# A change to a kernel

A Trainium2 kernel in raw Bass. Each change is traced through the code before it is run; then its result is given, and at the end why.

## The inputs

From the reference program:

~~~python
D_MODEL = 1024
BATCH = 1
SEQ = 512
DEPTH = 2
DEC_BATCH = 8
DEC_SEQ = 4
PAST_LEN = 4096
PAGE_SIZE = 128
POOL_WIDTH = 256
POOL_WINDOWS = (2, 4, 8, 16)
POOL_GROUPS = 4
POOL_GROUP_DIM = POOL_WIDTH // POOL_GROUPS
POOL_HIST = max(POOL_WINDOWS) - 1
CONV_WIDTH = 256
CONV_K = 31
CONV_HIST = CONV_K - 1
N_HEADS = 8
QK_NOPE = 64
QK_ROPE = 32
V_HEAD = 64
Q_LORA = 192
KV_LORA = 128
ROPE_BASE = 10000.0
Q_BLOCK = 128
SCONV_WIDTH = 256
SCONV_K = 3
SCONV_HIST = SCONV_K - 1
N_BRANCH = 4
IN_COLS = POOL_WIDTH + 2 * CONV_WIDTH + Q_LORA + KV_LORA + QK_ROPE + 3 * SCONV_WIDTH + N_BRANCH * D_MODEL
N_GROUPS = 4
EXPERTS_PER_GROUP = 4
N_EXPERTS = N_GROUPS * EXPERTS_PER_GROUP
TOP_K = 2
D_FF_EXPERT = 256
ALPHA = (2 * DEPTH) ** 0.25
BETA = (8 * DEPTH) ** -0.25
LN_EPS = 1e-5
RMS_EPS = 1e-6
kernel_name = 'hybrid_pool_conv_mla_shortconv_hmoe_step'
~~~

## The kernel

This version passes the check below. Parts that the changes do not touch are left out, as marked.

~~~python
from contextlib import ExitStack
import concourse.bass as bass
from concourse import mybir
ALU = mybir.AluOpType
ACT = mybir.ActivationFunctionType
AX = mybir.AxisListType
F32 = mybir.dt.float32
I32 = mybir.dt.int32
P = 128
D = 1024
KD = D // P
SEQ = 512
DB = 8
DS = 4
HP = SEQ // 2
HS = DB * DS // 2
HN = HP + HS
N = 2 * HN
DEPTH = 2
# ... lines 20 to 26 left out
NB = 4
NG, EPG, NE, FF = 4, 4, 16, 256
# ... lines 29 to 37 left out
SLOTS = 7
# ... lines 39 to 48 left out
def due(k, sem, n):
    return sem, k.base.get(sem.num, 0) + n
# ... lines 51 to 53 left out
    def step(self, ins):
        ins.then_inc(self.sem, 1)
        self.n += 1
# ... lines 57 to 59 left out
def slot_ready(k, pe, pos):
    fills = sum(p % SLOTS == pos % SLOTS and p not in POS_SKIP for p in range(pos + 1)) + (pos % SLOTS == POS_QK)
    pe.wait_ge(*due(k, k.w_in[pos % SLOTS], 16 * fills))
def slot(k, pos, tiles, width):
    return k.ring[:, pos % SLOTS, 0:tiles * width].rearrange("p (k n) -> p k n", k=tiles)
def fill(k, sp, pos, tiles, width, src):
    before = [p for p in range(pos) if p not in POS_SKIP]
    last = [n for n, p in enumerate(before) if p % SLOTS == pos % SLOTS]
    if last:
        sp.wait_ge(*due(k, k.w_free, last[-1] + 1))
    sp.dma_start(slot(k, pos, tiles, width), src).then_inc(k.w_in[pos % SLOTS], 16)
# ... lines 71 to 73 left out
POS_BRANCH = 8 + len(POS_SKIP)
# ... lines 75 to 82 left out
TOKENS = [(i * P, min(P, N - i * P)) for i in range(5)]
# ... lines 84 to 92 left out
def load_start(k):
    nc = k.nc
    @nc_block(nc)
    def _(block):
        @block.sync
        def _(sp):
            for i in range(4):
                sp.dma_start(k.xin[:, i, :], k.d["x_prompt"][0, i * P:(i + 1) * P, :]).then_inc(k.s_x[i], 16)
            for h in range(2):
                sp.dma_start(k.xins[0:HS, h, :],
                             k.d["x_sample"][4 * h:4 * h + 4].rearrange("b t d -> (b t) d")).then_inc(k.s_x[4], 16)
            first_inputs(k, sp, 0)
        @block.scalar
        def _(act):
            act.dma_start(k.ident[:], k.d["c_ident"]).then_inc(k.z_out, 16)
# ... lines 108 to 112 left out
            act.dma_start(k.pages[:], pt.broadcast_to([P, DB * NPAGE])).then_inc(k.s_const, 16)
            act.wait_ge(*due(k, k.s_set, 9))
# ... lines 115 to 121 left out
        def _(pool):
            for i, (t, v) in enumerate(((k.ones, 1.0), (k.eps[:, 0:1], LN_EPS), (k.eps[:, 1:2], RMS_EPS),
                                        (k.poolw, 0.0))):
                pool.memset(t if i in (1, 2) else t[:], v).then_inc(k.s_set, 1)
            pool.memset(k.valid[:, 0:4], 1.0).then_inc(k.s_set, 1)
            pool.memset(k.valid[:, 4:5], 0.0).then_inc(k.s_set, 1)
            pool.memset(k.bits[:, 0:1], 7).then_inc(k.s_set, 1)
            pool.memset(k.bits[:, 1:2], P - 1).then_inc(k.s_set, 1)
            pool.wait_ge(*due(k, k.s_set, 8))
            pool.memset(k.rotrep[:], 0.0).then_inc(k.s_set, 1)
            for n, t in enumerate((k.wuqn, k.wuqr)):
                pool.wait_ge(*due(k, k.s_set, 9 + n))
                pool.memset(t[QL - P:P, 1], 0.0).then_inc(k.s_set, 1)
            pool.wait_ge(*due(k, k.s_set, 11))
# ... lines 136 to 148 stand in the diff
            for u in range(8):
                pe.wait_ge(*due(k, k.s_x[u // 2], 16))
                for j in range(4):
                    f = 4 * (u % 2) + j
                    t = nc.tensor.transpose(k.ps[:, u, j * P:(j + 1) * P], k.xin[:, u // 2, f * P:(f + 1) * P], k.ident[:])
                t.then_inc(k.s_xt, 1)
            pe.wait_ge(*due(k, k.s_x[4], 32))
# ... lines 156 to 198 left out
def projection(k, sp, l, pos):
    w, c = A_WIDTH[pos], A_COLUMN[pos]
    src = rows(k.d["w_in"], l, KD)
    if pos == POS_QK:
        both = slot(k, pos, KD, w + ROPE)
        sp.dma_start(both[:, :, 0:w], src[:, :, c:c + w]).then_inc(k.w_in[pos], 16)
# ... lines 205 to 210 stand in the diff
    for g in range(2):
# ... lines 212 to 218 stand in the diff
    @nc_block(nc)
    def _(block):
        @block.sync
        def _(sp):
            one = bass.ds(l, 1)
# ... lines 224 to 229 stand in the diff
                sp.dma_start(k.wuqr[0:r, t].rearrange("p (h n) -> p h n", h=NH), src[:, :, NOPE:NOPE + ROPE]).then_inc(k.s_prm2, 16)
            sp.dma_start(k.wuk[:], d["w_uk"][one].rearrange("a p h n -> (a p) (h n)")).then_inc(k.s_prm2, 16)
            sp.dma_start(k.wuv[:], d["w_uv"][one].rearrange("a p h n -> (a p) (h n)")).then_inc(k.s_prm2, 16)
            for g in range(NG):
                o = 64 * (g % 2)
                sp.dma_start(k.poolw[o:o + 64, g // 2, o:o + 64], d["pool_w"][one, g].rearrange("a p n -> (a p) n")).then_inc(k.s_prm2, 16)
            sp.dma_start(k.router[:, :, 0:NG], rows(d["router_g"], l, KD)).then_inc(k.s_prm2, 16)
            sp.dma_start(k.router[:, :, NG:NG + NE], rows(d["router_e"], l, KD)).then_inc(k.s_prm2, 16)
            sp.dma_start(k.rbias[:, 0:NG], d["router_g_b"][one].broadcast_to([P, NG])).then_inc(k.s_prm2, 16)
            sp.dma_start(k.rbias[:, NG:NG + NE], d["router_e_b"][one].broadcast_to([P, NE])).then_inc(k.s_prm2, 16)
            sp.dma_start(d["new_pool_sample"][one, :, 0:POOLH - DS], d["state_pool"][one, :, DS:POOLH]).then_inc(k.s_kept, 16)
            sp.dma_start(d["new_conv_sample"][one, :, 0:CONVH - DS], d["state_conv"][one, :, DS:CONVH]).then_inc(k.s_kept, 16)
            projection(k, sp, l, SLOTS)
        @block.scalar
        def _(act):
            one = bass.ds(l, 1)
            for n, (dst, name, pat) in enumerate((
# ... lines 247 to 253 stand in the diff
            for c in range(2):
                act.dma_start(k.cw[:, c, :], d["conv_w"][one, :, c * P:(c + 1) * P].rearrange("a k p -> p (a k)")).then_inc(k.s_prm, 16)
                act.dma_start(k.sw[:, c, :], d["sconv_w"][one, :, c * P:(c + 1) * P].rearrange("a k p -> p (a k)")).then_inc(k.s_prm, 16)
# ... lines 257 to 263 left out
            for u, (name, c, pos) in enumerate(A_UNITS):
# ... lines 265 to 268 left out
                if name == "pool":
                    nc.scalar.copy(k.up_p[:, c, POOLH:POOLH + SEQ].rearrange("p (h n) -> p h n", h=2), prompt(src))
                    nc.scalar.copy(k.kcat[:, 0, c], src[:, :, HP:HN])
                    done(nc.scalar.copy(k.up_s[:, c].rearrange("p (h b) t -> p h b t", h=2)[:, :, :, POOLH:POOLH + DS], sample(src)))
                elif name == "b":
                    done(nc.scalar.activation(k.gb[:, c], src, ACT.Sigmoid))
# ... lines 275 to 281 stand in the diff
                    if c == 1:
                        last = nc.scalar.copy(k.qa[r:m, c], src[r:m])
                    done(last)
                elif name == "kva":
                    nc.scalar.activation(k.sqk[:], src, ACT.Square)
                    done(nc.scalar.copy(k.kva[:, 0], src))
# ... lines 288 to 309 left out
        def _(pe):
            pe.wait_ge(*due(k, k.s_hist, 64))
# ... lines 312 to 357 left out
        def _(dve):
            ch = Chain(k, dve, k.a_chain)
            v = nc.vector
            if l:
                v.tensor_scalar(k.idx[:], k.idx[:], float(k.n_pool * PAGE // 8), None, ALU.add).then_inc(k.s_idx, 1)
                v.tensor_scalar(k.wrow[:], k.wrow[:], float(NE * P), None, ALU.add).then_inc(k.s_idx, 1)
# ... lines 364 to 367 left out
            for c in range(2):
                for src, sums, view, t in ((k.up_p[:, c], k.wp, prompt, POOLH + SEQ), (k.up_s[:, c], k.ws, sample, POOLH + DS)):
                    last, step, i = src, 1, 0
                    for _ in range((2, 4)[c]):
# ... lines 372 to 376 left out
                        keep = {(0, 0): 0, (0, 1): 64, (1, 2): 0, (1, 3): 64}.get((c, i))
# ... lines 378 to 390 left out
                        last, step, i = out, 2 * step, i + 1
            dve.wait_ge(*due(k, k.a_evac, 7))
            for c in range(2):
                ch.step(v.tensor_tensor(k.glu_p[:, c, CONVH:].rearrange("p (h n) -> p h n", h=2), prompt(k.ga[:, c]), prompt(k.gb[:, c]), ALU.mult))
# ... lines 395 to 401 stand in the diff
            for tap in range(CONVK):
                for c in range(2):
                    for src, dst in zip(windows(k.glu_p, k.glu_s, c, tap), (prompt(k.y[:, c]), sample(k.y[:, c]))):
                        if tap == 0:
                            ch.step(v.tensor_scalar(dst, src, k.cw[:, c, 0:1], k.prm[:, 34 + c:35 + c], ALU.mult, ALU.add))
# ... lines 407 to 415 left out
            v.tensor_copy(k.stat[:, 0:1], k.prm[:, 32:33]).then_inc(k.a_done, 1)
# ... lines 417 to 426 left out
STEPS = 8
# ... lines 428 to 443 left out
def attend(k, l):
    nc, d, ps = k.nc, k.d, k.ps
# ... lines 446 to 454 left out
    def _(block):
        @block.sync
        def _(sp):
            one = bass.ds(l, 1)
            sp.dma_start(d["new_pool_prompt"][one, 0].rearrange("a t c -> (a t) c"), k.tail[0:POOLH, 0, :]).then_inc(k.s_out, 16)
            sp.dma_start(d["new_conv_prompt"][one, 0].rearrange("a t c -> (a t) c"), k.tail[0:CONVH, 1, :]).then_inc(k.s_out, 16)
            sp.dma_start(d["new_sconv_prompt"][one, 0].rearrange("a t c -> (a t) c"), k.tail[0:SCH, 2, :]).then_inc(k.s_out, 16)
            for b in range(DB):
                h, r = b // 4, DS * (b % 4)
                for s, (out, a, z) in enumerate(((d["new_pool_sample"], POOLH - DS, POOLH), (d["new_conv_sample"], CONVH - DS, CONVH))):
                    sp.dma_start(out[one, b, a:z].rearrange("a t c -> (a t) c"), k.stail[r:r + DS, s, h, :]).then_inc(k.s_out, 16)
                sp.dma_start(d["new_sconv_sample"][one, b].rearrange("a t c -> (a t) c"), k.stail[r + DS - SCH:r + DS, 2, h, :]).then_inc(k.s_out, 16)
            sp.wait_ge(*due(k, k.b_A, b_taken("A", B_AT["ckvn"] + 1)))
            sp.wait_ge(*due(k, k.b_D, b_taken("D", B_AT["krn"] + 1)))
            for dst, full, part, w in ((d["new_ckv_prompt"], k.ckvn, None, KVL), (d["new_krope_prompt"], k.krn, None, ROPE)):
                for i in range(4):
                    sp.dma_start(dst[one, 0, i * P:(i + 1) * P].rearrange("a t c -> (a t) c"), full[:, i, :]).then_inc(k.s_out, 16)
            for dst, part in ((d["new_ckv_sample"], k.ckvs), (d["new_krope_sample"], k.krs)):
                for h in range(2):
                    sp.dma_start(dst[one, 4 * h:4 * h + 4].rearrange("a b t c -> (a b t) c"), part[0:HS, h, :]).then_inc(k.s_out, 16)
# ... lines 475 to 494 left out
        def _(act):
            s = nc.scalar
            def take(name):
                act.wait_ge(*due(k, k.b_mm, B_AT[name] + 1))
# ... lines 499 to 524 left out
            for c in range(2):
                s.activation(k.bb[:, c], k.yc[:, c], ACT.Silu, scale=k.prm[:, 36 + c:37 + c], bias=k.prm[:, 38 + c:39 + c]).then_inc(k.b_sq, 1)
# ... lines 527 to 539 left out
            for i in range(TURNS + 2):
                if i < TURNS:
# ... lines 542 to 544 left out
                    for e in range(2):
                        s.activation(k.prob[:, i % 3, e, 0:width(i)], ps[:, S + 2 * (i % 2) + e, 0:width(i)], ACT.Exp, bias=k.nm[:, i, e:e + 1],
                                     scale=k.rqp[:, i // 4:i // 4 + 1], accum_out=k.sm[:, i, e:e + 1]).then_inc(k.c_exp, 1)
                j = i - 2
                if j >= 0:
                    if j >= 1:
                        act.wait_ge(*due(k, k.c_v, j))
                    for e in range(2):
                        act.wait_ge(*due(k, k.c_t, 2 * j + e + 1))
                        s.copy(k.probT[:, e, 0:width(j)], ps[:, T + e, 0:width(j)]).then_inc(k.c_pt, 1)
        @block.vector
        def _(dve):
            ch = Chain(k, dve, k.b_chD)
            v = nc.vector
            def take(name):
                dve.wait_ge(*due(k, k.b_mm, B_AT[name] + 1))
            def taken(ins):
                ins.then_inc(k.b_D, 1)
            def flat(t):
# ... lines 564 to 586 left out
            v.scalar_tensor_tensor(k.ckvT[:], k.kva[:, 0], k.prm[:, 42:43], k.rk[:], ALU.mult, ALU.mult).then_inc(k.b_ckv, 1)
# ... lines 588 to 607 left out
            for t in range(2):
                turned = (k.t1, k.t2)[t]
# ... lines 610 to 631 left out
            def block_out(qb):
# ... lines 633 to 639 left out
                v.tensor_tensor(k.oq[:, qb % 2].rearrange("p (n c) -> p n c", c=VH), ps[:, O + qb % 2, :].rearrange("p (n c) -> p n c", c=VH),
                                k.rs[:, n:n + 4].rearrange("p i e -> p (i e)")[:, :, None].broadcast_to([P, NH, VH]), ALU.mult).then_inc(k.c_on, 1)
# ... lines 642 to 661 left out
        def _(pe):
# ... lines 663 to 678 left out
            pe.wait_ge(*due(k, k.s_prm2, 16 * 14))
# ... lines 680 to 786 left out
def attend_sample(k, l):
    nc, ps = k.nc, k.ps
# ... lines 789 to 792 left out
    def _(block):
        @block.sync
        def _(sp):
            for x in k.prompt_sems:
# ... lines 797 to 822 left out
        def _(pe):
# ... lines 824 to 840 left out
            def scores(u):
# ... lines 842 to 844 left out
                half = u // STEPS
# ... lines 846 to 867 left out
            def finish(h):
                pe.wait_ge(*due(k, k.d_fin, h + 1))
                m.transpose(ps[:, MISC, 0:P], k.outs[:, h, :], k.ident[:]).then_inc(k.d_ft, 1)
# ... lines 871 to 899 left out
        def _(act):
            s = nc.scalar
            act.wait_ge(*due(k, k.d_m, 2))
            for h in range(2):
                s.activation(k.pn[:, h, :], k.sn[:, h, :], ACT.Exp, bias=k.nmx[:, h, 0:1], scale=SCALE, accum_out=k.sums[:, h, 0:1]).then_inc(k.d_pn, 1)
            def keep(u):
                for b in (0, 2):
                    act.wait_ge(*due(k, k.d_kt, 4 * u + b + 1))
                    if u >= 2:
                        act.wait_ge(*due(k, k.d_s, u - 1))
                    s.copy(k.kT[:, u % 2, b, :], ps[:, 0, :]).then_inc(k.d_kcA, 1)
            keep(0)
            for u in range(UNITS):
# ... lines 913 to 918 left out
                s.activation(k.fade[:, h, i:i + 1], k.mxs[:, h, i:i + 1], ACT.Exp, bias=k.nmx[:, h, i + 1:i + 2], scale=SCALE).then_inc(k.d_fade, 1)
# ... lines 920 to 924 left out
                s.copy(k.pT[:, u % 2].rearrange("p j n -> p (j n)"), ps[:, PT, :]).then_inc(k.d_ptc, 1)
        @block.vector
        def _(dve):
# ... lines 928 to 940 left out
            def keep(u):
                dve.wait_ge(*due(k, k.d_krt, u + 1))
                if u >= 2:
                    dve.wait_ge(*due(k, k.d_s, u - 1))
                v.tensor_copy(k.krT[:, u % 2], ps[:, KR, :]).then_inc(k.d_krc, 1)
                for b in (1, 3):
                    dve.wait_ge(*due(k, k.d_kt, 4 * u + b + 1))
                    v.tensor_copy(k.kT[:, u % 2, b, :], ps[:, 1, :]).then_inc(k.d_kcD, 1)
# ... lines 949 to 989 left out
def fill_branch(k, l, sp, mp, b):
    d, tiles = k.d, BRANCH_TILES[b]
    pos = POS_BRANCH + 2 * (NB * mp + b)
# ... lines 993 to 996 left out
def merge(k, l):
    nc, d, ps = k.nc, k.d, k.ps
# ... lines 999 to 1016 left out
    def _(block):
# ... lines 1018 to 1092 left out
        def _(act):
            s = nc.scalar
            act.wait_ge(*due(k, k.e_cm, 1))
            s.copy(k.cc[:, :, :, HP:HN], ps[:, 7, 0:P].rearrange("p (i h n) -> p i h n", i=4, h=2)).then_inc(k.e_c, 1)
            for n in range(len(units)):
# ... lines 1098 to 1101 left out
                s.copy(p1, A).then_inc(k.e_k, 1)
# ... lines 1103 to 1105 left out
                s.copy(u2, A).then_inc(k.e_k, 1)
# ... lines 1107 to 1109 left out
                s.copy(u3, A).then_inc(k.e_k, 1)
# ... lines 1111 to 1168 left out
CAP = 96
QUAD = 32
SPILL = 64
MORE = 16
FIXED = NE * CAP // P
TILES = FIXED + MORE * SPILL // P
# ... lines 1175 to 1185 left out
    for half in range(2):
# ... lines 1187 to 1189 left out
def norm_shift(dve, v, k, ch, s, i, r):
    dve.wait_ge(*due(k, s.sd, i + 1))
    ch.step(v.reciprocal(k.rn[0:r, i, 0:1], k.rn[0:r, i, 0:1]))
    ch.settle()
    v.scalar_tensor_tensor(k.rn[0:r, i, 1:2], k.mv[0:r, i, 0:1], -1.0, k.rn[0:r, i, 0:1], ALU.mult, ALU.mult).then_inc(s.rs, 1)
# ... lines 1195 to 1204 stand in the diff
    merged = k.merged.rearrange("p f h n -> p f (h n)")
    M = TILES
    last = l == DEPTH - 1
# ... lines 1208 to 1222 left out
    def _(block):
        @block.sync
        def _(sp):
            one = bass.ds(l, 1)
            sp.wait_ge(*due(k, k.s_out, 16 * (3 + 3 * DB + 8 + 4)))
            sp.wait_ge(*due(k, k.s_kept, 32))
            sp.wait_ge(*due(k, k.s_rows, 16 * 4))
            for i, (c, r) in enumerate(TOKENS):
                sp.dma_start(k.x1[0:r, i, :], k.x_rows[c:c + r]).then_inc(k.m_res, 16)
            if l:
                for n, name in enumerate(("ln2_g", "ln2_b")):
                    sp.dma_start(k.lnq[:, n, :], d[name][bass.ds(l - 1, 1)].broadcast_to([P, D])).then_inc(k.m_ln2, 16)
            for n, name in enumerate(("ln1_g", "ln1_b")):
                sp.dma_start(k.lnp[:, n, :], d[name][one].broadcast_to([P, D])).then_inc(k.m_ln, 16)
# ... lines 1237 to 1246 left out
            sp.wait_ge(*due(k, k.m_wo, 5))
            if l:
                sp.wait_ge(*due(k, n2.p, 2 * 5))
# ... lines 1250 to 1252 left out
            sp.wait_ge(*due(k, n1.x, 5))
            if last:
                for n, name in enumerate(("ln2_g", "ln2_b")):
                    sp.dma_start(k.lnp[:, n, :], d[name][one].broadcast_to([P, D])).then_inc(k.m_ln2, 16)
# ... lines 1257 to 1268 left out
            else:
                for i, (c, r) in enumerate(TOKENS):
                    if i < 4:
                        sp.wait_ge(*due(k, n2.x, i + 1))
                    else:
                        sp.wait_ge(*due(k, k.m_y, 1))
                    for lo, hi, dst in Y_OF[i]:
                        sp.dma_start(dst(d), k.x1[lo:hi, i, :]).then_inc(k.z_out, 16)
                sp.wait_ge(*due(k, k.z_out, 16 * (1 + sum(len(x) for x in Y_OF))))
        @block.gpsimd
        def _(pool):
            if l:
                pool.wait_ge(*due(k, k.m_ln2, 16 * 2))
                pool.wait_ge(*due(k, k.m_res, 16 * 5))
                for i, (c, r) in enumerate(TOKENS):
                    x = k.x1[0:r, i, :]
                    nc.gpsimd.tensor_tensor(x, x, k.lnq[0:r, 0, :], ALU.mult).then_inc(n2.p, 1)
                    pool.wait_ge(*due(k, n2.p, 2 * i + 1))
                    nc.gpsimd.tensor_tensor(x, x, k.lnq[0:r, 1, :], ALU.add).then_inc(n2.p, 1)
            for i, (c, r) in enumerate(TOKENS):
                pool.wait_ge(*due(k, n1.x, i + 1))
                pool.dma_start(k.x1_rows[c:c + r], k.x1[0:r, i, :]).then_inc(n1.st, 16)
            def gather(t):
                at = bass.IndirectOffsetOnAxis(ap=k.ids[:, t, 0:1], axis=0)
                pool.indirect_dma_start(k.xg[:, t % 2, :], None, k.x1_rows, at, bounds_check=N - 1, oob_is_err=False).then_inc(k.g_in[t % 2], 16)
# ... lines 1294 to 1304 left out
            pool.wait_ge(*due(k, n1.st, 16 * 5))
# ... lines 1306 to 1328 left out
            if last:
                pool.wait_ge(*due(k, k.m_ln2, 16 * 4))
                for i, (c, r) in enumerate(TOKENS[0:4]):
                    x = k.x1[0:r, i, :]
                    pool.wait_ge(*due(k, n2.z, i + 1))
                    nc.gpsimd.tensor_tensor(x, x, k.lnp[0:r, 0, :], ALU.mult).then_inc(k.m_y4, 1)
                    pool.wait_ge(*due(k, k.m_y4, i + 1))
                    nc.gpsimd.tensor_tensor(x, x, k.lnp[0:r, 1, :], ALU.add).then_inc(n2.x, 1)
                pool.wait_ge(*due(k, n2.z, 5))
                forget_experts(k, pool)
            else:
                for i, (c, r) in enumerate(TOKENS):
                    pool.wait_ge(*due(k, n2.z, i + 1))
                    pool.dma_start(k.x_rows[c:c + r], k.x1[0:r, i, :]).then_inc(n2.st, 16)
                pool.wait_ge(*due(k, n2.st, 16 * 5))
        @block.tensor
        def _(pe):
            m = nc.tensor
            def mix(i):
                c, r = TOKENS[i]
                if i >= 2:
                    pe.wait_ge(*due(k, n1.r, i - 1))
                for f in range(KD):
                    w = slot(k, POS_WO + f // 2, 2, D)
                    if r == P:
                        for half in range(2):
                            t = m.matmul(ps[:, 2 * (i % 2) + half, :], merged[:, f, c:c + r], w[:, f % 2, 512 * half:512 * half + 512],
                                         start=(f == 0), stop=(f == KD - 1))
                    else:
                        for q in range(4):
                            t = m.matmul(ps[r * q:r * q + r, 2 * (i % 2), 0:256], merged[:, f, c:c + r], w[:, f % 2, 256 * q:256 * q + 256],
                                         start=(f == 0), stop=(f == KD - 1), skip_group_check=True)
# ... lines 1361 to 1371 stand in the diff
                pe.wait_ge(*due(k, n1.c, i + 1))
                for f in range(KD):
                    t = m.matmul(ps[0:r, 6, i * 20:(i + 1) * 20], k.x1T[:, i % 2, f, 0:r], k.router[:, f, :], start=(f == 0), stop=(f == KD - 1))
                t.then_inc(k.m_lg, 1)
            for i in range(4):
# ... lines 1377 to 1382 stand in the diff
                    logits(i - 3)
            turn1(3)
            logits(2)
# ... lines 1386 to 1388 left out
            pe.wait_ge(*due(k, k.m_hot, 1))
# ... lines 1390 to 1393 left out
            m.matmul(ps[:, 7, 5 * NE:6 * NE], k.ones[:], seen[:, 5 * NE:6 * NE], start=True, stop=True).then_inc(k.m_pos, 1)
# ... lines 1395 to 1408 left out
            def loaded(g, w):
                if g < NE:
                    pe.wait_ge(*due(k, (k.w_gu, k.w_dn)[w][g % WSETS], (32, 16)[w] * (g // WSETS + 1)))
                else:
                    pe.wait_ge(*due(k, k.o_in[g % WSETS][w], (32, 16)[w] * ((g - NE) // WSETS + 1)))
# ... lines 1414 to 1451 left out
                if t >= 1:
                    down(t - 1)
                turn_h(t)
# ... lines 1455 to 1462 stand in the diff
        @block.scalar
        def _(act):
            s = nc.scalar
            def keep(i):
                c, r = TOKENS[i]
                act.wait_ge(*due(k, n1.t, i + 1))
                if i >= 2:
                    act.wait_ge(*due(k, k.m_lg, i - 1))
# ... lines 1471 to 1487 stand in the diff
            act.wait_ge(*due(k, k.m_r, 2))
            s.activation(k.e2[:], k.e2[:], ACT.Exp).then_inc(k.m_ra, 1)
            def keep_rows(t):
# ... lines 1491 to 1493 left out
                s.copy(k.xgT[:, t % 2].rearrange("p (b f) n -> p b (f n)", b=2), ps[:, 4:6, :]).then_inc(k.m_xtc, 1)
            def keep_out(t):
# ... lines 1496 to 1498 left out
                s.copy(k.out[:, t % 2, 0:512], ps[:, 0, :]).then_inc(k.m_yA, 1)
            keep_rows(0)
            for t in range(M):
# ... lines 1502 to 1504 left out
                if t >= 2:
                    act.wait_ge(*due(k, k.m_h, t - 1))
                s.activation(k.sgf[:, t % 2, :], ps[:, 6 + t % 2, 0:FF], ACT.Silu).then_inc(k.m_sg, 1)
# ... lines 1508 to 1517 stand in the diff
            for i in range(5):
# ... lines 1519 to 1530 stand in the diff
            ch = Chain(k, dve, k.m_chain)
            def step(ins):
# ... lines 1533 to 1538 stand in the diff
                if l:
                    dve.wait_ge(*due(k, n2.p, 2 * i + 2))
                dve.wait_ge(*due(k, k.m_wo, i + 1))
                x = k.x1[0:r, i, :]
# ... lines 1543 to 1556 stand in the diff
            T5, T80 = [P, 5, 4], [P, 5, NE]
            dve.wait_ge(*due(k, k.m_lg, 5))
            ch.step(v.tensor_tensor(k.lg[:, 0:4], ps[:, 6, 0:80].rearrange("p (i c) -> p i c", c=20),
                                    k.rbias[:, None, :].broadcast_to([P, 4, 20]), ALU.add))
            step(v.tensor_tensor(k.lg[0:32, 4], ps[0:32, 6, 80:100], k.rbias[0:32], ALU.add))
            gl = k.lg[:, :, 0:NG]
            step(v.tensor_reduce(k.gm[:], gl, AX.X, ALU.max))
            v.tensor_tensor(k.ge[:], gl, spread(k.gm, T5), ALU.subtract).then_inc(k.m_r, 1)
# ... lines 1565 to 1572 left out
            def first(best, hot, n):
# ... lines 1574 to 1585 left out
            v.tensor_tensor(k.e2[:], b2, b1, ALU.subtract).then_inc(k.m_r, 1)
# ... lines 1587 to 1590 left out
            v.tensor_tensor(k.seen[:, 5, :], k.seen[:, 4, :], k.both[:, 4, :], ALU.add).then_inc(k.m_hot, 1)
            dve.wait_ge(*due(k, k.m_ra, 1))
            step(v.tensor_reduce(k.gw[:], k.ge[:], AX.X, ALU.add))
            step(v.reciprocal(k.gw[:], k.gw[:]))
            dve.wait_ge(*due(k, k.m_ra, 2))
            step(v.tensor_scalar(b1, k.e2[:], 1.0, None, ALU.add))
            step(v.reciprocal(b1, b1))
            step(v.tensor_tensor(b1, b1, k.gw[:], ALU.mult))
            step(v.tensor_tensor(b2, b1, k.e2[:], ALU.mult))
            ch.step(v.tensor_copy(k.meta[:, :, :, 2], k.b12[:]))
            dve.wait_ge(*due(k, k.m_pos, 1))
# ... lines 1602 to 1611 stand in the diff
            step(v.scalar_tensor_tensor(k.far[:], pos, float(CAP), k.off[:, None, :].broadcast_to(T80), ALU.is_ge, ALU.mult))
            step(v.tensor_tensor(k.addr[:], pos, k.far[:], ALU.add))
            step(v.tensor_tensor(k.addr[:], k.addr[:], k.first_e[:, None, :].broadcast_to(T80), ALU.add))
            flat_hot = k.hot.rearrange("p n i e -> p n (i e)")
            step(v.tensor_tensor(flat_hot, flat_hot, k.addr.rearrange("p i e -> p (i e)")[:, None, :].broadcast_to([P, 2, 5 * NE]), ALU.mult))
            step(v.tensor_reduce(k.slotf[:], k.hot[:], AX.X, ALU.add))
# ... lines 1618 to 1624 left out
            for n in range(2):
                ch.settle()
                v.tensor_tensor(k.here[:, n], k.iota_p[:, None, :].broadcast_to([P, 5, P]),
                                k.sloti[:, n, :, None].broadcast_to([P, 5, P]), ALU.is_equal).then_inc(k.m_slot, 1)
# ... lines 1629 to 1632 left out
            v.tensor_scalar(k.ids.rearrange("p t c -> p c t"), back[:, 0:2, :], float(LOST), None, ALU.add).then_inc(k.m_ids, 1)
# ... lines 1634 to 1661 left out
            for i, (c, r) in enumerate(TOKENS):
                dve.wait_ge(*due(k, k.m_rows[i], 32))
                x = k.x1[0:r, i, :]
                step(v.scalar_tensor_tensor(x, x, ALPHA, k.pairs[0:r, i, 0, :], ALU.mult, ALU.add))
                step(v.tensor_tensor(x, x, k.pairs[0:r, i, 1, :], ALU.add))
                norm_stats(dve, v, k, ch, n2, i, r)
# ... lines 1668 to 1673 stand in the diff
                dve.wait_ge(*due(k, n2.z, 5))
                step(v.tensor_tensor(x, x, k.lnp[0:TOKENS[4][1], 0, :], ALU.mult))
                v.tensor_tensor(x, x, k.lnp[0:TOKENS[4][1], 1, :], ALU.add).then_inc(k.m_y, 1)
def forget_caches(k, pool):
# ... lines 1678 to 1680 left out
    first = k.pool_sems[0].num
    pool.dma_reset(range(first, first + len(k.pool_sems)))
    pool.sem_clear(range(first, first + len(k.pool_sems)))
def forget_experts(k, pool):
    first = k.pool_sems[0].num
    pool.dma_reset(range(first, first + len(k.pool_sems)))
    pool.sem_clear(range(first, first + len(k.pool_sems)))
class Tiles:
    pass
def build(nc, dram):
# ... lines 1691 to 1693 left out
    with ExitStack() as ctx:
        ctx.enter_context(nc.allow_non_contiguous_dma(reason="small parameters, features onto partitions"))
        def sb(name, shape, dt=F32):
            return ctx.enter_context(nc.sbuf_tensor(name, shape, dt))
        k.ps = ctx.enter_context(nc.psum_tensor("ps", [P, 8, 512], F32))
# ... lines 1699 to 1704 left out
        k.ident, k.ones, k.rot = sb("ident", [P, P]), sb("ones", [P, P]), sb("rot", [P, P])
# ... lines 1706 to 1711 left out
        k.eps, k.prm, k.cw, k.sw = sb("eps", [P, 2]), sb("prm", [P, 44]), sb("cw", [P, 2, CONVK]), sb("sw", [P, 2, SCK])
        k.wuqn, k.wuqr = sb("wuqn", [P, 2, 512]), sb("wuqr", [P, 2, 256])
        k.wuk, k.wuv, k.poolw = sb("wuk", [P, 512]), sb("wuv", [P, NH * VH]), sb("poolw", [P, 2, P])
        k.router, k.rbias = sb("router", [P, KD, NG + NE]), sb("rbias", [P, NG + NE])
# ... lines 1716 to 1718 left out
        def take(*shape):
            nonlocal at
            size = 1
            for x in shape:
                size *= x
            assert at + size <= ARENA, (at, shape)
            t = arena[:, at:at + size]
            at += size
            if len(shape) == 1:
                return t
            names = "abcd"[:len(shape)]
            return t.rearrange(f"p ({' '.join(names)}) -> p {' '.join(names)}", **dict(zip(names, shape)))
# ... lines 1731 to 1788 left out
        k.lnp = take(2, D)
# ... lines 1790 to 1794 left out
        k.cmp, k.here, k.into, k.sent = take(MORE, NE), take(2, 5, P), take(10, TILES), take(2, 5, 3, TILES)
        at = queries + 4 * 2 * HN + KD * 2 * HN
        k.x1 = take(5, D)
        k.lg = take(5, 20)
        k.g1, k.ge, k.es, k.o1, k.o2 = (take(5, 4) for _ in range(5))
# ... lines 1800 to 1805 stand in the diff
        k.x1T = k.xT.rearrange("p f h n -> p (f h n)")[:, 0:2 * D].rearrange("p (s k n) -> p s k n", s=2, k=KD)
        k.pairs = space[:, WSETS * WSET - 10 * D:WSETS * WSET].rearrange("p (i c n) -> p i c n", i=5, c=2)
        assert WSETS * WSET - 10 * D >= SLOTS * SLOT
        k.lnq = space[:, 5 * SLOT:6 * SLOT].rearrange("p (c n) -> p c n", c=2)
# ... lines 1810 to 1817 stand in the diff
        k.x1_rows = nc.dram_tensor("x1_rows", [N, D], F32, kind="Internal").ap()
        k.y_rows = nc.dram_tensor("y_rows", [2 * N, D], F32, kind="Internal").ap()
        k.gate_table = d["exp_w_gate"].rearrange("l e (p k) n -> (l e p) (k n)", k=KD)
# ... lines 1821 to 1827 left out
        k.base, k.per_layer = {}, []
        def layer(name, count):
            k.per_layer.append((sem(name), count))
            return k.per_layer[-1][0]
# ... lines 1832 to 1838 stand in the diff
        k.b_qr, k.b_kk, k.b_chD = layer("b_qr", 2), layer("b_kk", 2), layer("b_chD", 51)
        k.c_s, k.c_t, k.c_v, k.c_m, k.c_exp = sem("c_s"), sem("c_t"), sem("c_v"), sem("c_m"), sem("c_exp")
        k.c_on, k.c_pt, k.c_ct, k.c_cc = sem("c_on"), sem("c_pt"), sem("c_ct"), sem("c_cc")
        k.d_sn, k.d_krt, k.d_krc, k.d_kt = layer("d_sn", 1), layer("d_krt", 16), layer("d_krc", 16), layer("d_kt", 64)
        k.d_kcA, k.d_kcD, k.d_s, k.d_m, k.d_exp = layer("d_kcA", 32), layer("d_kcD", 32), layer("d_s", 16), layer("d_m", 18), layer("d_exp", 16)
        k.d_fade, k.d_pt, k.d_ptc, k.d_pv, k.d_o = layer("d_fade", 16), layer("d_pt", 16), layer("d_ptc", 16), layer("d_pv", 16), layer("d_o", 17)
        k.d_pn, k.d_pnt, k.d_pnc, k.d_pvn, k.d_fin = layer("d_pn", 2), layer("d_pnt", 1), layer("d_pnc", 1), layer("d_pvn", 1), layer("d_fin", 2)
        k.d_ft, k.d_lat, k.d_chain, k.d_krl = layer("d_ft", 2), layer("d_lat", 2), layer("d_chain", 55), layer("d_krl", 16)
        k.e_cm, k.e_c, k.e_g, k.e_sg, k.e_p = layer("e_cm", 1), layer("e_c", 1), layer("e_g", 80), layer("e_sg", 64), layer("e_p", 32)
        k.e_mg, k.e_t = layer("e_mg", 32), layer("e_t", 24)
# ... lines 1849 to 1855 stand in the diff
        k.m_ht, k.m_htc, k.m_dn, k.m_yA, k.m_yD = layer("m_ht", 20), layer("m_htc", 20), layer("m_dn", 20), layer("m_yA", 20), layer("m_yD", 20)
        k.w_gu, k.w_dn = [layer(f"w_gu{i}", 128) for i in range(WSETS)], [layer(f"w_dn{i}", 64) for i in range(WSETS)]
        k.w_in = [layer(f"w_in{i}", n) for i, n in enumerate((112, 96, 96, 96, 112, 96, 112))]
# ... lines 1859 to 1861 left out
        assert [s.num for s in k.pool_sems] == list(range(k.c_in[0].num, k.c_in[0].num + len(k.pool_sems)))
        k.g_in, k.y_out = k.pool_sems[0:2], k.pool_sems[2:4]
        k.o_in = [k.pool_sems[4 + 2 * i:6 + 2 * i] for i in range(WSETS)]
        k.prompt_sems = [k.c_s, k.c_t, k.c_v, k.c_m, k.c_exp, k.c_on, k.c_pt, k.c_ct, k.c_cc]
        n1, n2 = Tiles(), Tiles()
        n1.mv, n1.sd, n1.rs, n1.z, n1.x = (layer(f"n1_{name}", 5) for name in ("mv", "sd", "rs", "z", "x"))
        n1.t, n1.c, n1.r, n1.st = layer("n1_t", 5), layer("n1_c", 5), layer("n1_r", 5), k.pool_sems[13]
# ... lines 1869 to 1876 stand in the diff
            attend_sample(k, l)
            merge(k, l)
            experts(k, l, *norms)
            for x, n in k.per_layer:
                k.base[x.num] = k.base.get(x.num, 0) + n
INS = ['x_prompt', 'x_sample', 'cache_ckv', 'cache_krope', 'state_pool', 'state_conv', 'state_sconv', 'page_table',
       'ln1_g', 'ln1_b', 'ln2_g', 'ln2_b', 'w_in', 'pool_w', 'pool_scale', 'conv_w', 'conv_b', 'conv_ln_g', 'conv_ln_b',
# ... lines 1884 to 1892 left out
def constants():
# ... lines 1894 to 1896 left out
    half = np.concatenate([np.arange(HP), past + np.arange(HS) % DS])
    pos = np.concatenate([half, np.concatenate([HP + np.arange(HP), past + np.arange(HS) % DS])])
# ... lines 1899 to 1941 left out
~~~

## The check

Each version is built for the chip and then run in the instruction-level simulator with its race detector on. The run must end, and the outputs must be finite and agree with the reference within bounds. A version can fail by a data race, a semaphore race, a deadlock, NaN or inf, wrong values, a read of memory that it has not written, or a refusal by the build. The simulator fills memory that was never written with NaN and refuses most reads of bytes that still belong to an earlier tile.

## Change 1, to the kernel above

~~~diff
--- before.py
+++ after.py
@@ -136,13 +136,14 @@
             pool.memset(k.valid[0:32, 4:5], 1.0).then_inc(k.s_set, 1)
             pool.memset(k.seen[:, 0, :], 0.0).then_inc(k.s_set, 1)
             pool.memset(k.run[:], 0.0).then_inc(k.s_set, 1)
+            pool.memset(k.bits[:, 2:3], 6).then_inc(k.s_set, 1)
             for t, pattern, base, step in ((k.first_e[:], [[CAP, NE]], 0, 0), (k.iota_u[:], [[1, MORE]], 0, 0),
                                            (k.more_e[:], [[-CAP, NE]], (NE - 1) * CAP, 0), (k.wrow[:], [[0, 1]], 0, 1),
                                            (k.iota_p[:], [[1, P]], 0, 0), (k.iota_t[:], [[1, TILES]], 0, 0),
                                            (k.meta[:, :, :, 0], [[0, 2], [P, 5]], -LOST, 1),
                                            (k.meta[:, :, :, 1], [[N, 2], [P, 5]], -LOST, 1)):
                 pool.iota(t, pattern, base=base, channel_multiplier=step, allow_small_or_imprecise_dtypes=True).then_inc(k.s_set, 1)
-            pool.wait_ge(*due(k, k.s_set, 22))
+            pool.wait_ge(*due(k, k.s_set, 23))
         @block.tensor
         def _(pe):
             pe.wait_ge(*due(k, k.z_out, 16))
@@ -205,6 +206,7 @@
         sp.dma_start(both[:, :, w:w + ROPE], src[:, :, C_KV + KVL:C_KV + KVL + ROPE]).then_inc(k.w_in[pos], 16)
     else:
         fill(k, sp, pos, KD, w, src[:, :, c:c + w])
+EARLY = (2,) + (5,) * (DEPTH - 1)
 def first_inputs(k, sp, l):
     d, one = k.d, bass.ds(l, 1)
     sp.dma_start(k.hpool[0:120, :], d["state_pool"][one].rearrange("a b t c -> (a b t) c")).then_inc(k.s_hist, 16)
@@ -212,7 +214,7 @@
         sp.dma_start(k.hconv[0:120, g, :],
                      d["state_conv"][one, 4 * g:4 * g + 4].rearrange("a b t c -> (a b t) c")).then_inc(k.s_hist, 16)
     sp.dma_start(k.hsc[0:16, :], d["state_sconv"][one].rearrange("a b t c -> (a b t) c")).then_inc(k.s_hist, 16)
-    for pos in range(SLOTS):
+    for pos in range(EARLY[l]):
         projection(k, sp, l, pos)
 def project(k, l):
     nc, d, ps = k.nc, k.d, k.ps
@@ -224,6 +226,8 @@
             if l:
                 for x in k.prompt_sems:
                     sp.sem_clear(x)
+            for pos in range(EARLY[l], SLOTS):
+                projection(k, sp, l, pos)
             for t, r in ((0, P), (1, QL - P)):
                 src = d["w_uq"][one, t * P:t * P + r, :].rearrange("a p (h n) -> p (a h) n", h=NH)
                 sp.dma_start(k.wuqn[0:r, t].rearrange("p (h n) -> p h n", h=NH), src[:, :, 0:NOPE]).then_inc(k.s_prm2, 16)
@@ -247,7 +251,8 @@
                     (k.prm[:, 32:34], "pool_scale", "a (c p) -> p (a c)"), (k.prm[:, 34:36], "conv_b", "a (c p) -> p (a c)"),
                     (k.prm[:, 36:38], "conv_ln_g", "a (c p) -> p (a c)"), (k.prm[:, 38:40], "conv_ln_b", "a (c p) -> p (a c)"),
                     (k.prm[:, 42:43], "kv_norm_g", "a (c p) -> p (a c)"), (k.prm[:, 0:KD], "ln2_g", "a (c p) -> p (a c)"),
-                    (k.prm[:, KD:2 * KD], "ln2_b", "a (c p) -> p (a c)"))):
+                    (k.prm[:, KD:2 * KD], "ln2_b", "a (c p) -> p (a c)"),
+                    (k.prm[:, 2 * KD:3 * KD], "ln1_g", "a (c p) -> p (a c)"), (k.prm[:, 3 * KD:4 * KD], "ln1_b", "a (c p) -> p (a c)"))):
                 act.dma_start(dst, d[name][one].rearrange(pat, p=P)).then_inc(k.s_prm, 16)
             act.dma_start(k.prm[:, 40:41], d["q_norm_g"][one, 0:P].rearrange("a p -> p a")).then_inc(k.s_prm, 16)
             act.dma_start(k.prm[0:QL - P, 41:42], d["q_norm_g"][one, P:QL].rearrange("a p -> p a")).then_inc(k.s_prm, 16)
@@ -275,7 +280,7 @@
                 elif name == "qa":
                     r = min(m, QL - c * P)
                     if c == 0:
-                        act.wait_ge(*due(k, k.s_prm, 16 * 13))
+                        act.wait_ge(*due(k, k.s_prm, 16 * 15))
                         act.wait_ge(*due(k, k.a_zero, 5))
                     nc.scalar.activation(k.sqq[0:r, c], src[0:r], ACT.Square)
                     last = nc.scalar.activation(k.qa[0:r, c], src[0:r], ACT.Identity, scale=k.prm[0:r, 40 + c:41 + c])
@@ -395,7 +400,7 @@
                 ch.step(v.tensor_tensor(k.glu_s[:, c].rearrange("p (h b) t -> p h b t", h=2)[:, :, :, CONVH:], sample(k.ga[:, c]), sample(k.gb[:, c]), ALU.mult))
                 ch.step(v.tensor_tensor(k.kcat[:, 1, c], k.ga[:, c, :, HP:HN], k.gb[:, c, :, HP:HN], ALU.mult))
             ch.settle()
-            dve.wait_ge(*due(k, k.s_prm, 16 * 13))
+            dve.wait_ge(*due(k, k.s_prm, 16 * 15))
             def windows(src_p, src_s, c, tap):
                 return (src_p[:, c, tap:tap + SEQ].rearrange("p (h n) -> p h n", h=2),
                         src_s[:, c].rearrange("p (h b) t -> p h b t", h=2)[:, :, :, tap:tap + DS])
@@ -1195,10 +1200,10 @@
 def norm_root(act, nc, k, s, i, r):
     act.wait_ge(*due(k, s.mv, i + 1))
     nc.scalar.activation(k.rn[0:r, i, 0:1], k.mv[0:r, i, 1:2], ACT.Sqrt, bias=k.eps[0:r, 0:1]).then_inc(s.sd, 1)
-def norm_apply(act, nc, k, s, i, r):
+def norm_apply(act, nc, k, s, i, r, out=None):
     x = k.x1[0:r, i, :]
     act.wait_ge(*due(k, s.rs, i + 1))
-    nc.scalar.activation(x, x, ACT.Identity, scale=k.rn[0:r, i, 0:1], bias=k.rn[0:r, i, 1:2]).then_inc(s.z, 1)
+    nc.scalar.activation(x if out is None else out, x, ACT.Identity, scale=k.rn[0:r, i, 0:1], bias=k.rn[0:r, i, 1:2]).then_inc(s.z, 1)
 def experts(k, l, n1, n2):
     nc, d, ps = k.nc, k.d, k.ps
     flat = k.xT.rearrange("p f h n -> p f (h n)")
@@ -1361,11 +1366,11 @@
                 t.then_inc(k.m_wo, 1)
             def turn1(i):
                 c, r = TOKENS[i]
-                pe.wait_ge(*due(k, n1.x, i + 1))
+                pe.wait_ge(*due(k, n1.z, i + 1))
                 if i >= 1:
                     pe.wait_ge(*due(k, n1.c, i))
                 for f in range(KD):
-                    t = m.transpose(ps[:, 4 + f // 4, (f % 4) * P:(f % 4) * P + r], k.x1[0:r, i, f * P:(f + 1) * P], k.ident[0:r, 0:r])
+                    t = m.transpose(ps[:, 4 + f // 4, (f % 4) * P:(f % 4) * P + r], k.xg[0:r, i % 2, f * P:(f + 1) * P], k.ident[0:r, 0:r])
                 t.then_inc(n1.t, 1)
             def logits(i):
                 c, r = TOKENS[i]
@@ -1377,6 +1382,9 @@
                 slot_ready(k, pe, POS_WO + i)
             for i in range(5):
                 mix(i)
+                if i == 0:
+                    pe.wait_ge(*due(k, k.m_gr, 1))
+                    m.matmul(ps[:, 7, 0:NG + NE], k.ones[:], k.brow[:], start=True, stop=True).then_inc(k.m_br, 1)
                 if i >= 2:
                     turn1(i - 2)
                 if i >= 3:
@@ -1455,8 +1463,10 @@
             down(M - 1)
             for i, (c, r) in enumerate([] if last else TOKENS):
                 pe.wait_ge(*due(k, n2.z, i + 1))
-                if i >= 2:
+                if 2 <= i < 4:
                     pe.wait_ge(*due(k, n2.c, i - 1))
+                if i == 4:
+                    pe.wait_ge(*due(k, k.m_td, 1))
                 for f in range(KD):
                     t = m.transpose(ps[:, 4 + 2 * (i % 2) + f // 4, (f % 4) * P:(f % 4) * P + r], k.x1[0:r, i, f * P:(f + 1) * P], k.ident[0:r, 0:r])
                 t.then_inc(n2.t, 1)
@@ -1471,17 +1481,21 @@
                 s.copy(k.x1T[:, i % 2, :, 0:r].rearrange("p (b f) n -> p b f n", b=2),
                        ps[:, 4:6, :].rearrange("p b (f n) -> p b f n", f=4)[:, :, :, 0:r]).then_inc(n1.c, 1)
             for i in range(5):
+                r = TOKENS[i][1]
+                if i == 4:
+                    act.wait_ge(*due(k, k.m_wo, 5))
+                    for q in range(4):
+                        t = s.copy(k.out[0:r, 1, 256 * q:256 * q + 256], ps[r * q:r * q + r, 0, 0:256])
+                    t.then_inc(k.m_tail, 1)
                 if i >= 2:
                     keep(i - 2)
                 if i == 4:
-                    act.wait_ge(*due(k, k.m_wo, 5))
-                    r = TOKENS[i][1]
-                    for q in range(4):
-                        t = s.copy(k.xg[0:r, 0, 256 * q:256 * q + 256], ps[r * q:r * q + r, 0, 0:256])
-                    t.then_inc(k.m_tail, 1)
-                norm_root(act, nc, k, n1, i, TOKENS[i][1])
-                norm_apply(act, nc, k, n1, i, TOKENS[i][1])
-            keep(3)
+                    keep(3)
+                norm_root(act, nc, k, n1, i, r)
+                if i >= 2:
+                    act.wait_ge(*due(k, n1.t, i - 1))
+                    act.wait_ge(*due(k, n1.x, i - 1))
+                norm_apply(act, nc, k, n1, i, r, k.xg[0:r, i % 2, :])
             keep(4)
             act.wait_ge(*due(k, k.m_r, 1))
             s.activation(k.ge[:], k.ge[:], ACT.Exp).then_inc(k.m_ra, 1)
@@ -1508,10 +1522,10 @@
                 if t >= 1:
                     keep_out(t - 1)
             keep_out(M - 1)
-            def turned(i):
+            def turned(i, half=KD):
                 c, r = TOKENS[i]
                 act.wait_ge(*due(k, n2.t, i + 1))
-                for f in range(KD):
+                for f in range(half):
                     t = s.activation(flat[:, f, c:c + r], ps[:, 4 + 2 * (i % 2) + f // 4, (f % 4) * P:(f % 4) * P + r], ACT.Identity,
                                      scale=k.prm[:, f:f + 1], bias=k.prm[:, KD + f:KD + f + 1])
                 t.then_inc(n2.c, 1)
@@ -1519,12 +1533,12 @@
                 norm_root(act, nc, k, n2, i, TOKENS[i][1])
                 if i >= 1:
                     norm_apply(act, nc, k, n2, i - 1, TOKENS[i - 1][1])
-                if i >= 2 and not last:
+                if 2 <= i < 4 and not last:
                     turned(i - 2)
             norm_apply(act, nc, k, n2, 4, TOKENS[4][1])
             if not last:
-                turned(3)
-                turned(4)
+                turned(3, KD // 2)
+                turned(4, KD // 2)
         @block.vector
         def _(dve):
             v = nc.vector
@@ -1533,6 +1547,12 @@
                 ch.step(ins)
                 ch.settle()
             step(v.memset(k.lg[:], 0.0))
+            T20 = [P, KD, NG + NE]
+            step(v.tensor_tensor(k.rb[:], k.router[:], k.prm[:, 3 * KD:4 * KD, None].broadcast_to(T20), ALU.mult))
+            v.tensor_reduce(k.brow[:], k.rb.rearrange("p f c -> p c f"), AX.X, ALU.add).then_inc(k.m_gr, 1)
+            step(v.tensor_tensor(k.router[:], k.router[:], k.prm[:, 2 * KD:3 * KD, None].broadcast_to(T20), ALU.mult))
+            dve.wait_ge(*due(k, k.m_br, 1))
+            step(v.tensor_tensor(k.rbias[:], k.rbias[:], ps[:, 7, 0:NG + NE], ALU.add))
             dve.wait_ge(*due(k, k.m_ln, 16 * 2))
             dve.wait_ge(*due(k, k.m_res, 16 * 5))
             for i, (c, r) in enumerate(TOKENS):
@@ -1543,14 +1563,14 @@
                 mixed = ps[:, 2 * (i % 2):2 * (i % 2) + 2, :]
                 if r < P:
                     dve.wait_ge(*due(k, k.m_tail, 1))
-                    mixed = k.xg[0:r, 0, :].rearrange("p (b n) -> p b n", b=2)
+                    mixed = k.out[0:r, 1, :].rearrange("p (b n) -> p b n", b=2)
                 v.scalar_tensor_tensor(x.rearrange("p (b n) -> p b n", b=2), x.rearrange("p (b n) -> p b n", b=2), ALPHA, mixed,
                                        ALU.mult, ALU.add).then_inc(n1.r, 1)
                 dve.wait_ge(*due(k, n1.r, i + 1))
                 norm_stats(dve, v, k, ch, n1, i, r)
                 norm_shift(dve, v, k, ch, n1, i, r)
                 dve.wait_ge(*due(k, n1.z, i + 1))
-                step(v.tensor_tensor(x, x, k.lnp[0:r, 0, :], ALU.mult))
+                step(v.tensor_tensor(x, k.xg[0:r, i % 2, :], k.lnp[0:r, 0, :], ALU.mult))
                 v.tensor_tensor(x, x, k.lnp[0:r, 1, :], ALU.add).then_inc(n1.x, 1)
             def spread(t, shape):
                 return t[:, :, None].broadcast_to(shape)
@@ -1602,10 +1622,9 @@
             pos = ps[:, 7, 0:5 * NE].rearrange("p (i e) -> p i e", e=NE)
             count = ps[:, 7, 5 * NE:6 * NE]
             a, b = k.run[:, 0], k.run[:, 1]
-            step(v.tensor_scalar(k.off[:], count, float(CAP), None, ALU.is_gt))
-            for n in range(1, 7):
-                out = a[:, 8:8 + NE] if n == 6 else k.off[:]
-                step(v.scalar_tensor_tensor(out, count, float(CAP + n * SPILL), k.off[:], ALU.is_gt, ALU.add))
+            step(v.tensor_scalar(k.over[:], count, float(SPILL - 1 - CAP), 0.0, ALU.add, ALU.max))
+            step(v.tensor_tensor(k.over[:], k.over[:], k.bits[:, 2:3].broadcast_to([P, NE]), ALU.logical_shift_right))
+            step(v.tensor_copy(a[:, 8:8 + NE], k.over[:]))
             for n, (x, y) in enumerate(((a, b), (b, a), (a, b), (b, a))):
                 step(v.tensor_tensor(y[:, 8:8 + NE], x[:, 8:8 + NE], x[:, 8 - (1 << n):8 - (1 << n) + NE], ALU.add))
             step(v.scalar_tensor_tensor(k.off[:], a[:, 7:7 + NE], float(SPILL), k.more_e[:], ALU.mult, ALU.add))
@@ -1668,6 +1687,17 @@
                 if i >= 1:
                     norm_shift(dve, v, k, ch, n2, i - 1, TOKENS[i - 1][1])
             norm_shift(dve, v, k, ch, n2, 4, TOKENS[4][1])
+            def turned(i, first=0):
+                c, r = TOKENS[i]
+                dve.wait_ge(*due(k, n2.t, i + 1))
+                for f in range(first, KD):
+                    t = v.tensor_scalar(flat[:, f, c:c + r], ps[:, 4 + 2 * (i % 2) + f // 4, (f % 4) * P:(f % 4) * P + r],
+                                        k.prm[:, f:f + 1], k.prm[:, KD + f:KD + f + 1], ALU.mult, ALU.add)
+                t.then_inc(k.m_td, 1)
+            if not last:
+                turned(2)
+                turned(3, KD // 2)
+                turned(4, KD // 2)
             if last:
                 x = k.x1[0:TOKENS[4][1], 4, :]
                 dve.wait_ge(*due(k, k.m_ln2, 16 * 4))
@@ -1800,6 +1830,7 @@
         k.gm, k.r1, k.gw, k.e2 = (take(5) for _ in range(4))
         k.b12, k.slotf, k.hot, k.which, k.off = take(2, 5), take(2, 5), take(2, 5, NE), take(MORE), take(NE)
         k.both, k.addr, k.far, k.none = take(5, NE), take(5, NE), take(5, NE), take(MORE)
+        k.rb, k.brow = take(KD, NG + NE), take(NG + NE)
         k.wt, k.bn, k.mv, k.rn = take(TILES), take(2, 2, 6), take(5, 2), take(5, 2)
         staged = k.xT.rearrange("p f h n -> p (f h n)")
         k.xgT, k.xg = staged[:, 0:2 * D].rearrange("p (s k n) -> p s k n", s=2, k=KD), staged[:, 2 * D:4 * D].rearrange("p (s n) -> p s n", s=2)
@@ -1810,8 +1841,9 @@
         k.seen, k.run = sb("seen", [P, 6, NE]), sb("run", [P, 2, 8 + NE])
         k.valid, k.before = sb("valid", [P, 5]), sb("before", [P, P])
         k.first_e, k.iota_u, k.more_e, k.wrow = sb("first_e", [P, NE]), sb("iota_u", [P, MORE]), sb("more_e", [P, NE]), sb("wrow", [P, 1])
-        k.iota_p, k.iota_t, k.bits = sb("iota_p", [P, P]), sb("iota_t", [P, TILES]), sb("bits", [P, 2], I32)
+        k.iota_p, k.iota_t, k.bits = sb("iota_p", [P, P]), sb("iota_t", [P, TILES]), sb("bits", [P, 3], I32)
         k.sloti, k.tile_i = sb("sloti", [P, 2, 5], I32), sb("tile_i", [P, 2, 5], I32)
+        k.over = sb("over", [P, NE], I32)
         k.wids, k.ids = sb("wids", [P, MORE], I32), sb("ids", [P, TILES, 2], I32)
         k.meta = sb("meta", [P, 2, 5, 3])
         k.x_rows = nc.dram_tensor("x_rows", [N, D], F32, kind="Internal").ap()
@@ -1832,7 +1864,7 @@
         k.s_const, k.s_set, k.s_xt, k.s_xc, k.s_idx, k.s_rows, k.z_out = sem("s_const"), sem("s_set"), sem("s_xt"), sem("s_xc"), sem("s_idx"), sem("s_rows"), sem("z_out")
         k.s_x = [sem(f"s_x{i}") for i in range(5)]
         k.w_free = layer("w_free", 38)
-        k.s_hist, k.s_prm, k.s_prm2, k.s_out, k.s_kept = layer("s_hist", 64), layer("s_prm", 208), layer("s_prm2", 224), layer("s_out", 624), layer("s_kept", 32)
+        k.s_hist, k.s_prm, k.s_prm2, k.s_out, k.s_kept = layer("s_hist", 64), layer("s_prm", 240), layer("s_prm2", 224), layer("s_out", 624), layer("s_kept", 32)
         k.a_mm, k.a_evac, k.a_zero, k.a_done, k.a_chain = layer("a_mm", 19), layer("a_evac", 19), layer("a_zero", 5), layer("a_done", 2), layer("a_chain", 176)
         k.b_mm, k.b_A, k.b_D, k.b_zero, k.b_sq = layer("b_mm", 27), layer("b_A", 16), layer("b_D", 11), layer("b_zero", 1), layer("b_sq", 3)
         k.b_yc, k.b_z, k.b_qn, k.b_ckv, k.b_kr = layer("b_yc", 2), layer("b_z", 1), layer("b_qn", 2), layer("b_ckv", 1), layer("b_kr", 3)
@@ -1849,7 +1881,9 @@
         k.e_k, k.e_a, k.e_s, k.e_x = layer("e_k", 48), layer("e_a", 48), layer("e_s", 64), layer("e_x", 4)
         k.m_ln, k.m_res, k.m_wo, k.m_wid = layer("m_ln", 32), layer("m_res", 80), layer("m_wo", 5), layer("m_wid", 1)
         k.m_tail = layer("m_tail", 1)
-        k.m_lg, k.m_r, k.m_ra, k.m_chain, k.m_hot = layer("m_lg", 5), layer("m_r", 2), layer("m_ra", 2), layer("m_chain", 108), layer("m_hot", 1)
+        k.m_gr, k.m_br = k.s_x[2], k.s_x[3]
+        k.per_layer += [(k.m_gr, 1), (k.m_br, 1)]
+        k.m_lg, k.m_r, k.m_ra, k.m_chain, k.m_hot = layer("m_lg", 5), layer("m_r", 2), layer("m_ra", 2), layer("m_chain", 107), layer("m_hot", 1)
         k.m_pos, k.m_slot, k.m_back, k.m_ids, k.m_ln2 = layer("m_pos", 1), layer("m_slot", 2), layer("m_back", 1), layer("m_ids", 1), sem("m_ln2")
         k.m_rows = [layer(f"m_rows{i}", 32) for i in range(5)]
         k.m_xt, k.m_xtc, k.m_gu, k.m_sg, k.m_h = layer("m_xt", 20), layer("m_xtc", 20), layer("m_gu", 20), layer("m_sg", 20), layer("m_h", 20)
@@ -1869,8 +1903,10 @@
         n2.mv, n2.sd, n2.rs, n2.z, n2.x, n2.t, n2.c = k.prompt_sems[0:7]
         n2.st, n2.p = k.pool_sems[14], k.prompt_sems[8]
         k.m_y4, k.m_y = k.prompt_sems[5], k.prompt_sems[7]
+        k.m_td = k.prompt_sems[7]
         norms = (n1, n2)
         load_start(k)
+        k.base[k.m_gr.num] = k.base[k.m_br.num] = 16
         for l in range(DEPTH):
             project(k, l)
             attend(k, l)
~~~

### Trace

1. The diff, in order.
- load: `k.bits[:, 2:3]` memset to 6, final `s_set` wait 22 to 23.
- `EARLY=(2,5)`: `first_inputs` loads fewer ring slots; `project` loads the rest on SP.
- `prm[:, 16:32]` receives ln1_g and ln1_b; `s_prm` waits 13 to 15, total 208 to 240.
- `norm_apply` gains `out`; n1 normalised rows go to `xg[i%2]`; `turn1` waits `n1.z` and reads `xg`.
- PE adds a matmul into bank 7 (`m_gr`, `m_br`); DVE scales `router` and extends `rbias`.
- Tail copy goes to `k.out[0:r,1]`; ACT loop reordered.
- Final transposes: DVE shares `turned`, with `m_td` and banks 4 to 7.
- Spill count by int32 shift; `rb`, `brow`, `over` allocated; `m_chain` 108 to 107.
- `m_gr`, `m_br` alias `s_x[2]`, `s_x[3]`, base 16; `m_td` is `prompt_sems[7]`.

2. `s_set`. Four memsets, two of `valid`, two of `bits` give 8; `rotrep` 9; wuq 11; then `valid[0:32]` 12, `seen` 13, `run` 14, new `bits` 15, eight iotas 23. The final wait matches. Earlier thresholds precede the addition. `bits` is now `[P, 3]`.

3. Ring loads. Layer 0: slots 0,1 in `load_start`, 2..6 at the head of `project`. Layer 1: 0..4 early, 5,6 in `project`. Each position is loaded exactly once per layer, so `w_in` totals stand. For pos below 7 `last` is empty, so `fill` adds no `w_free` wait. Do slots 5,6 in layer 1 still have readers? They are issued in a later block than the experts one, on SP behind the `sem_clear` of `prompt_sems`, a clear that itself needs all engines to have left the experts block. Moving these loads later adds no hazard with the slots' earlier users. The PE waits `w_in` through `slot_ready`. The caller of `first_inputs(…,1)` is left out.

4. `s_prm`. List entries 5+2+2=9, plus q_norm 2, plus 4 from cw/sw: 15, 15*16=240. Both printed waits, ACT at "qa" and DVE, are 16*15. Columns: ln2 at 0:16, ln1 at 16:32, pool_scale at 32. No overlap. Other waits on `s_prm` may lie in omitted lines.

5. Router algebra. logits should be (z*g+b)·R. `rb = router * prm[24:32]`, `brow` sums f per partition, ones-matmul sums partitions: b·R on every row. `router *= prm[16:24]` gives g*R. Feature order is f*P+p for both `rows(...)` use in the matmul and "a (c p) -> p (a c)". `router` and `rbias` are reloaded in each `project`, so scaling is not applied twice. `rb` is settled by `step` before the reduce reads it; `router` is overwritten only after the settled read. PE reads `brow` after `m_gr`. Does `logits(0)` see the scaled router? It waits `n1.c` 1, from `n1.t`, from `n1.z`, from `n1.rs`, which DVE issues after the settled router step. Ordered.

6. Handshake at the start. PE: `mix(0)` has no DVE wait, then waits `m_gr` 1. DVE: reduce raises `m_gr`, then waits `m_br` 1. PE writes bank 7, DVE reads it after completion; PE meanwhile writes banks 2,3. The next bank 7 write is after `m_hot`, later on DVE. Only one PSUM input in the DVE add. No cycle.

7. Borrowed semaphores. `s_x[2]`, `s_x[3]` get one DMA of 16 each in `load_start`, waited for by PE at 16. Base is set to 16 after `load_start` has been traced, so its own waits are not shifted; experts(0) waits 17. After layer 0 the `per_layer` loop makes 17; layer 1 waits 18. The increments total 18. A project-side wait on `s_x` is not printed.

8. ACT, PE and DVE for n1. ACT i=0,1: root, apply into xg[0], xg[1]. i=2: `keep(0)` needs `n1.t` 1; PE runs `mix(2)` (`n1.r` 1) then `turn1(0)` (`n1.z` 1). Then apply(2) into xg[0] waits `n1.t` 1 and `n1.x` 1: both readers of tile 0 finished. i=3: keep(1), `n1.t` 2 after `mix(3)` with `n1.r` 2; apply(3) waits 2 and 2.
i=4: ACT waits `m_wo` 5. PE after logits(0) runs mix(4), needing `n1.r` 3; DVE tile 2 gave that before its own norm. Tail copied. keep(2): `n1.t` 3 needs `n1.z` 3 and `n1.c` 2, done; `m_lg` 1 done. keep(3): `n1.t` 4 needs `n1.z` 4 and `n1.c` 3, present; `m_lg` 2 is logits(1), which precedes turn1(3). root(4): DVE tile 4 needs `m_wo` 5, `m_tail` 1, both met. apply(4) waits `n1.t` 3, `n1.x` 3. keep(4): `m_lg` 3 is logits(2), needing `n1.c` 3. Everything advances.

9. The removed `n1.x` wait in `turn1`. It guarded `x1` after the affine; PE now reads `xg`, guarded by `n1.z`. DVE writes `x1` after `n1.z`, when ACT has finished reading it. Later gathers overwrite `xg` after routing, which follows `m_lg` 5, hence all n1 transposes, and DVE's own reads. `x1T` is xT[0:2D], `xg` is xT[2D:4D]: disjoint, 4096 of 8*544=4352.

10. `k.out[0:r,1]`. ACT writes it after `m_wo` 5, when `merged` and the wo slots are dead; DVE reads it after `m_tail`. Its `take` line is left out, so an alias with a live buffer cannot be traced. Its row has D columns by the `0:512` halves. ACT's later `keep_out` follows routing, hence this read.

11. n2 transposes, layer 0. Even tiles use banks 4,5, odd ones 6,7. PE i=2 waits `n2.c` 1 (ACT turned(0)), i=3 waits `n2.c` 2, i=4 waits `m_td` 1. DVE turned(2) reads banks 4,5 for all 8 f and raises `m_td` on its last instruction; the Trainium skill's TensorE page calls DVE strict FIFO, so the earlier reads are finished too. Tile 3: ACT f 0..3 reads bank 6, DVE f 4..7 bank 7. Tile 4: ACT bank 4, DVE bank 5. No bank is shared between engines at once, which the PSUM page requires. `flat` writes are disjoint in f. ACT i=4 skips turned(2): tile 2 has one owner. DVE turned(2) waits `n2.t` 3, which needs `n2.z` 3 and `n2.c` 1; rs values were given before. No cycle.

12. `m_td` name. `prompt_sems[7]` is `m_y` only in the last layer, where `m_td` is unused; it is cleared in `attend_sample` and at `project(1)`. `n2.c` now reaches 4 rather than 5; printed waits ask for at most 2. An unseen wait for 5 cannot be excluded.

13. Spill count. (count+64-1-96)>>6: 96 gives 63>>6=0; 97 gives 64>>6=1; 160 gives 127>>6=1; 161 gives 2; 544 gives 511>>6=7, as seven thresholds up to 480 gave. max 0 protects count below 33. Is the int shift exact? The DVE operands page of the Trainium skill says logical shifts work on raw bits; `over` and `bits` are both int32, and the fp32 values are integers. The copy converts to float into `run`, whose first 8 columns are zero.

14. `m_chain`. Spill steps 7 become 3 (-4); rb, router, rbias add 3: 108-1=107. Matches, so layer 1 waits stay aligned.

15. Space. `take` grows by 160+20 floats; `over` 64 bytes, `bits` 4. The ARENA total cannot be formed. `rb`, `brow` follow `none` in the region that already holds x1 and lg, live from the block start.

16. Weighing. Neither a cycle, an uncovered reader nor a count mismatch appeared. The riskiest new access is ACT overwriting `xg[i % 2]`, closed by `act.wait_ge(*due(k, n1.t, i - 1))` and the `n1.x` wait beside it. Remaining doubt: unseen aliases of `k.out`, unseen waits, and the arena bound. The forecast is a pass.

Verdict before the run: it passes the check (chance of passing: 84 in 100).

### Result

The version passed the check. It also gave the right result on a Trainium2 chip.

## Why change 1 passed

A near version deadlocked:

~~~text
DeadlockException: Deadlock detected!
simulate(): machine quiescent with 49 timeline(s) still parked — deadlock:
  core 0 I-13336: parked on SemWait { wait: SyncWait { sync_type: semaphore, id: 181, ant_name: Some("m_wo"), wait_mode: sem_ge_imm, wait_value: Some(10), wait_reg: None }, receive_overhead_ns: 0 }
  core 0 I-13451: parked on SemWait { wait: SyncWait { sync_type: semaphore, id: 252, ant_name: Some("n1_x"), wait_mode: sem_ge_imm, wait_value: Some(6), wait_reg: None }, receive_overhead_ns: 8 }
[cut]
~~~

From that version to this one:

~~~diff
--- before.py
+++ after.py
@@ -1884,5 +1884,5 @@
         k.m_gr, k.m_br = k.s_x[2], k.s_x[3]
         k.per_layer += [(k.m_gr, 1), (k.m_br, 1)]
-        k.m_lg, k.m_r, k.m_ra, k.m_chain, k.m_hot = layer("m_lg", 5), layer("m_r", 2), layer("m_ra", 2), layer("m_chain", 108), layer("m_hot", 1)
+        k.m_lg, k.m_r, k.m_ra, k.m_chain, k.m_hot = layer("m_lg", 5), layer("m_r", 2), layer("m_ra", 2), layer("m_chain", 107), layer("m_hot", 1)
         k.m_pos, k.m_slot, k.m_back, k.m_ids, k.m_ln2 = layer("m_pos", 1), layer("m_slot", 2), layer("m_back", 1), layer("m_ids", 1), sem("m_ln2")
         k.m_rows = [layer(f"m_rows{i}", 32) for i in range(5)]
~~~

The count is the easiest thing to break here. `due` adds `k.base` to each threshold, and after every layer `k.base` grows by the declared count, not by the increments that happened. The change replaces the seven spill-count steps (one `ALU.is_gt` step and the loop's six) by three. It adds three steps for `k.rb`, `k.router` and `k.rbias`. So 108 - 4 + 3 = 107, and `layer("m_chain", 107)` states exactly that.

The near version declared 108. Layer 0 runs, since its base is 0. In layer 1 the base is 108 while the semaphore stands at 107. After `step(v.memset(k.lg[:], 0.0))` the semaphore is 108, and the settle wants 109 (the body of `settle` is left out). DVE likely stops there. `m_gr` is then never raised, so PE stops after `mix(0)`.

The message fits. `m_wo` wait 10 is base 5 plus 5, likely SP's `due(k, k.m_wo, 5)`, and PE gets only to 6. `n1_x` wait 6 is base 5 plus 1, likely Pool's first `due(k, n1.x, i + 1)`. The message is cut and does not show the DVE wait. The rule comes from the code.

The trace in hindsight. The forecast was right. Step 14 decided it: "-4" and three added steps give 107, "so layer 1 waits stay aligned", and the near version's deadlock confirms it. The recounts of 23 for `s_set`, 240 for `s_prm`, 17 and 18 for the borrowed semaphores, and 4 for `n2.c` agree with the code. Step 3 rested on a guess that the clear needs all engines out of the experts block, and on the unseen caller of `first_inputs`. Step 10 left the place of `k.out` open, step 12 an unseen wait, and step 15 the arena bound. The pass settles these for the build and the simulated run, and the chip run also gave the right result.

To carry over. When a change adds or removes chained steps in a layer whose waits start from a declared per-layer count, recount the increments and compare with the declaration. A declaration one too high first blocks in the second layer.
